# A change to a kernel

A Trainium2 kernel in raw Bass. Each change is traced through the code before it is run; then its result is given, and at the end why.

## The inputs

From the reference program:

~~~python
D_MODEL = 2048
BATCH = 1
SEQ = 256
DEPTH = 1
CHUNK = 64
Q_BLOCK = 128
ATTN_WIDTH = D_MODEL // 2
SSM_WIDTH = D_MODEL - ATTN_WIDTH
N_HEADS = 8
HEAD_DIM = ATTN_WIDTH // (2 * N_HEADS)
V_DIM = 2 * HEAD_DIM
ROT_DIM = HEAD_DIM // 4
ROPE_THETA = 500000.0
SSM_GROUP = 16
N_SSM_GROUPS = SSM_WIDTH // SSM_GROUP
SSM_STATE = 64
D_FF = 256 * ((8 * D_MODEL // 3 + 255) // 256)
IN_COLS = 3 * ATTN_WIDTH + SSM_WIDTH
N_MOD = 9
EPS = 1e-6
NEG_INF = -1e30
kernel_name = "hymba_diffattn_s5_macaron_block"
~~~

The reference program's inputs, by name, type and shape:

~~~text
x: float32 [1, 256, 2048]
c: float32 [1, 2048]
positions: int32 [1, 256]
w_ada: float32 [1, 2048, 18432]
b_ada: float32 [1, 18432]
ffn1_norm: float32 [1, 2048]
ffn1_w1: float32 [1, 2048, 5632]
ffn1_w3: float32 [1, 2048, 5632]
ffn1_w2: float32 [1, 5632, 2048]
mix_norm: float32 [1, 2048]
w_in: float32 [1, 2048, 4096]
q_norm: float32 [1, 64]
k_norm: float32 [1, 64]
lambda_q1: float32 [1, 64]
lambda_k1: float32 [1, 64]
lambda_q2: float32 [1, 64]
lambda_k2: float32 [1, 64]
attn_subln: float32 [1, 128]
ssm_a_re: float32 [1, 64, 64]
ssm_a_im: float32 [1, 64, 64]
ssm_log_dt: float32 [1, 64]
ssm_b_re: float32 [1, 64, 64, 16]
ssm_b_im: float32 [1, 64, 64, 16]
ssm_c_re: float32 [1, 64, 16, 64]
ssm_c_im: float32 [1, 64, 16, 64]
ssm_d: float32 [1, 64, 16]
w_glu: float32 [1, 1024, 1024]
b_glu: float32 [1, 1024]
ssm_out_norm: float32 [1, 1024]
w_out: float32 [1, 2048, 2048]
ffn2_norm: float32 [1, 2048]
ffn2_w1: float32 [1, 2048, 5632]
ffn2_w3: float32 [1, 2048, 5632]
ffn2_w2: float32 [1, 5632, 2048]
~~~

## The kernel

This version passes the check below. Parts that the changes do not touch are left out, as marked.

~~~python
from contextlib import ExitStack
import numpy as np
import concourse.bass as bass
from concourse import mybir
F32 = mybir.dt.float32
F32R = mybir.dt.float32r
I32 = mybir.dt.int32
ACT = mybir.ActivationFunctionType
ALU = mybir.AluOpType
AX = mybir.AxisListType
P = 128
D = 2048
T = 256
TT = T // P
KD = D // P
NB = 512
F = 5632
THIRDS = (4, 4, 3)
AW = 1024
# ... lines 20 to 25 stand in the diff
NT = GROUPS * ST // P
EPS = 1e-6
LAM_INIT = 0.8 - 0.6
NEG = -1e30
# ... lines 30 to 35 left out
INV_FREQ = [float(v) for v in (np.float32(500000.0) ** (-np.arange(0, 16, 2, dtype=np.float32) / np.float32(16)))]
SIN_SCALE = float(np.nextafter(np.float32(TWO_PI), np.float32(0)))
FFN_QUADS = sum(8 * n + 4 * n for n in THIRDS)
Q_FFN1 = 0
Q_WIN = FFN_QUADS
Q_GLU = Q_WIN + 32
Q_OUT = Q_GLU + 4
Q_FFN2 = Q_OUT + 16
FFN_PAIRS = sum(n + 2 for n in THIRDS)
J_FFN1 = 0
# ... lines 46 to 71 stand in the diff
          ssm_c_im, ssm_d, w_glu, b_glu, ssm_out_norm, w_out,
          ffn2_norm, ffn2_w1, ffn2_w3, ffn2_w2, out):
    ctx = ExitStack()
    with ctx:
        def sb(name, shape, dt=F32):
            return ctx.enter_context(nc.sbuf_tensor(name, [P] + shape, dt))
        def overlay(first, *specs):
            with ExitStack() as s:
                if first:
                    s.enter_context(nc.sbuf_tensor(f"skip_{specs[0][0]}", [P, first // 4], F32))
                return [s.enter_context(nc.sbuf_tensor(n, [P] + shape, dt)) for n, shape, dt in specs]
        def sem(name):
            return ctx.enter_context(nc.semaphore(name))
        X = sb("X", [TT, D])
# ... lines 86 to 92 left out
        ident = sb("ident", [P])
        ones = sb("ones", [P])
        iota_t = sb("iota_t", [T])
        cols = sb("cols", [328])
# ... lines 97 to 105 left out
        half_pi = sb("half_pi", [1])
        magic = sb("magic", [2])
# ... lines 108 to 118 stand in the diff
        gt_hi, gt_lo, s1, g, ada, acc, gate = overlay(
            0, ("gt_hi", [16, T], F32R), ("gt_lo", [16, T], F32R), ("s1", [TT, NB], F32),
# ... lines 121 to 126 left out
        v_tok, ao, u_tok, q_tok, k_tok, ut = overlay(
# ... lines 128 to 130 left out
        late_cs, late_zin = overlay(8 * K, ("late_cs", [2, T], F32), ("late_zin", [2, T], F32))
        kp0, xx0, yy0, nf, ab, cs3, zin0, zz, back = overlay(
# ... lines 133 to 152 stand in the diff
        acc_b = ps("acc_b", 2)
        tr = ps("tr", 2)
        misc = ps("misc", 2)
        pairs = [acc_a, acc_b]
# ... lines 157 to 160 left out
        quads_used = sem("quads_used")
        job_read = [sem("job_a_read"), sem("job_b_read")]
# ... lines 163 to 165 left out
        tr_written = sem("tr_written")
        tr_hi = sem("tr_hi")
        tr_free = sem("tr_free")
        gate_diag = sem("gate_diag")
        gate_bcast = sem("gate_bcast")
        gate_saved = sem("gate_saved")
        x_added = sem("x_added")
# ... lines 173 to 182 left out
        ssum = sem("ssum")
# ... lines 184 to 189 left out
        rms_in = sem("rms_in")
        rms_out = sem("rms_out")
        mix_in = sem("mix_in")
        mix2_in = sem("mix2_in")
# ... lines 194 to 199 left out
        zin_ready = sem("zin_ready")
        scanned = sem("scanned")
# ... lines 202 to 207 stand in the diff
        mx_ready = sem("mx_ready")
        p_ready = sem("p_ready")
        a_ready = sem("a_ready")
        at_ready = sem("at_ready")
        o_ready = sem("o_ready")
        o_read = sem("o_read")
        ang_ready = sem("ang_ready")
        trig_ready = sem("trig_ready")
        lam_in = sem("lam_in")
        lam_ex = sem("lam_ex")
        ao_ready = sem("ao_ready")
        yg_ready = sem("yg_ready")
        ysum_ready = sem("ysum_ready")
        sig_ready = sem("sig_ready")
        y2_ready = sem("y2_ready")
        C_ARE, C_AIM, C_LDT = 0, 32, 64
        C_COND, C_N1, C_N2, C_N3, C_OUTN, C_SUBLN = 96, 112, 128, 144, 160, 168
# ... lines 225 to 229 left out
        win_v, glu_v, wout_v = wv(w_in), wv(w_glu), wv(w_out)
# ... lines 231 to 233 left out
        def cols512(v, k, n):
            return v[:, 4 * k:4 * k + 4, bass.ds(n * NB, NB)]
# ... lines 236 to 259 left out
            return []
# ... lines 261 to 266 stand in the diff
            return range((s - FIRST_STEP) * NT // (32 - FIRST_STEP), (s + 1 - FIRST_STEP) * NT // (32 - FIRST_STEP))
        block = ctx.enter_context(nc.Block())
        @block.sync
        def _(sp):
            def load_quad(q, di, src):
                if q >= 4 or not isinstance(di, int):
                    sp.wait_ge(split, q - 3 + di)
                sp.dma_start(raw[:, q % 4], src).then_inc(raw_landed[q % 4], 16)
            def load_ada(b, db, k):
                if 4 * b + k >= 2:
                    sp.wait_ge(ada_fma, 4 * (4 * b + k) - 4 + 16 * db)
# ... lines 278 to 307 left out
            def ffn(layer, q0, j0, t0, w1, w3, w2):
                for t, (blk, n, qu, qd, _, _) in enumerate(thirds(q0, j0, t0)):
                    def up(i):
                        for s in range(8):
                            load_quad(qu + s, 8 * i, cols512((w1, w3)[s // 4], s % 4, blk + i))
                            if layer == 1:
# ... lines 314 to 320 stand in the diff
                        load_quad(qd + s, 0, cols512(w2[:, 4 * blk:4 * (blk + n)], s % n, s // n))
# ... lines 322 to 324 left out
            for s in range(32):
                load_quad(Q_WIN + s, 0, cols512(win_v, s % 4, WIN_JOBS[s // 4]))
                if s == 4:
                    sp.wait_ge(tr_free, T_H2 + 8)
                    sp.dma_start(dskip[:], ssm_d.rearrange("a g c -> a (g c)").to_broadcast([P, SW]))\
# ... lines 330 to 335 stand in the diff
                                 allow_slow_non_contiguous=True).then_inc(mix2_in, 16)
# ... lines 337 to 346 stand in the diff
                sp.dma_start(out_v[:, :, n * NB:(n + 1) * NB], X[:, :, n * NB:(n + 1) * NB]).then_inc(out_done, 16)
            sp.wait_ge(out_done, 64)
        @block.scalar
        def _(act):
            def round_quad(q, di):
                act.wait_ge(raw_landed[q % 4], 16 * (q // 4 + 1) + 4 * di)
                if q >= 2 or not isinstance(di, int):
                    act.wait_ge(quads_used, q - 1 + di)
                nc.scalar.activation(w_hi[:, q % 2], raw[:, q % 4], ACT.Copy).then_inc(rounded, 1)
# ... lines 356 to 358 left out
            def h_norm(base, x_ready_n):
                if x_ready_n:
                    act.wait_ge(x_added, x_ready_n)
                else:
                    act.wait_ge(x_in, 16)
                for t in range(TT):
                    nc.scalar.activation(xs[:, t], X[:, t], ACT.Square, accum_out=ssq[:, t:t + 1]).then_inc(ssum, 1)
            def hi_scaled(bank, m, hi, k0, scale, bias):
                act.wait_ge(tr_written, bank + 1)
                for kk in range(2):
                    k = 2 * m + kk
                    last = nc.scalar.activation(hi[:, k0 + k], tr[:, bank % 2, kk * T:(kk + 1) * T], ACT.Identity,
                                                bias=bias(k), scale=scale(k))
                last.then_inc(tr_hi, 1)
            def hi_plain(bank, dst):
                act.wait_ge(tr_written, bank + 1)
                nc.scalar.activation(dst, tr[:, bank % 2], ACT.Copy).then_inc(tr_hi, 1)
# ... lines 376 to 383 left out
            def save_gate(gg, n):
                act.wait_ge(gate_bcast, gg + 1)
                nc.scalar.activation(gate[:, n * NB:(n + 1) * NB], misc[:, 1], ACT.Copy).then_inc(gate_saved, 1)
# ... lines 387 to 418 left out
            def copy_bank(bank, dst):
                act.wait_ge(tr_written, bank + 1)
                nc.scalar.activation(dst, tr[:, bank % 2], ACT.Copy).then_inc(tr_free, 1)
# ... lines 422 to 473 left out
            def cos_sin(r):
# ... lines 475 to 482 left out
                nc.scalar.activation(cs[r % 4][:, 1], nf[:, r % 2], ACT.Sin, scale=-SIN_SCALE)
# ... lines 484 to 492 stand in the diff
                    for m in range(4):
                        copy_bank(T_U + m, ut[:, 2 * m:2 * m + 2].rearrange("p k t -> p (k t)"))
# ... lines 495 to 502 left out
                for r in tile_steps(s - 1):
                    if r + 2 < NT:
# ... lines 505 to 547 stand in the diff
        def _(dve):
            chain = [0]
            rms = [0]
            v = nc.vector
            def link(ins):
                chain[0] += 1
                ins.then_inc(dve_c, 1)
                dve.wait_ge(dve_c, chain[0])
            def split_quad(q, di):
                dve.wait_ge(rounded, q + 1 + di)
                if q >= 2 or not isinstance(di, int):
                    dve.wait_ge(quads_used, q - 1 + di)
                v.tensor_tensor(w_lo[:, q % 2], raw[:, q % 4], w_hi[:, q % 2].bitcast(F32), ALU.subtract)\
                    .then_inc(split, 1)
# ... lines 562 to 583 left out
            def inv_rms(ins):
                ins.then_inc(rms_in, 1)
                rms[0] += 1
                dve.wait_ge(rms_out, rms[0])
            def h_norm(ss0, dst, src):
                for t in range(TT):
                    rms[0] += 1
                    dve.wait_ge(rms_out, rms[0])
                    v.tensor_scalar(dst[:, t], src[:, t], rstd[:, t:t + 1], None, ALU.mult).then_inc(xs_ready, 1)
            def lo_scaled(bank, m, hi, lo, k0, scale, bias, tmp):
                dve.wait_ge(tr_hi, hi_count(bank) + 1)
                for kk in range(2):
                    k = 2 * m + kk
                    ins = v.tensor_scalar(tmp[:, m % 2, kk * T:(kk + 1) * T], tr[:, bank % 2, kk * T:(kk + 1) * T],
                                          scale(k), bias(k), ALU.mult, ALU.add)
                link(ins)
                v.tensor_tensor(lo[:, k0 + 2 * m:k0 + 2 * m + 2].rearrange("p k t -> p (k t)"), tmp[:, m % 2],
                                hi[:, k0 + 2 * m:k0 + 2 * m + 2].rearrange("p k t -> p (k t)").bitcast(F32),
                                ALU.subtract).then_inc(tr_free, 1)
# ... lines 603 to 609 left out
            def lo_gt(bank, dk, b):
                dve.wait_ge(tr_hi, hi_count(bank[0]) + b + 1 + bank[1])
                dst = bass.ds(4 * dk + 2 * b, 2)
                v.tensor_tensor(gt_lo[:, dst].rearrange("p k t -> p (k t)"), tr[:, b],
                                gt_hi[:, dst].rearrange("p k t -> p (k t)").bitcast(F32), ALU.subtract)\
                    .then_inc(tr_free, 1)
            def add_x(pair, pi, job_quads, n, gsem):
                dve.wait_ge(quads_used, job_quads)
                if gsem is not None:
                    dve.wait_ge(gate_saved, gsem)
                for t in range(TT):
                    ins = v.tensor_tensor(g[:, t], pairs[pair][:, t], gate[:, n * NB:(n + 1) * NB], ALU.mult)
                ins.then_inc(job_read[pair], 1)
                dve.wait_ge(job_read[pair], pi + 1)
                for t in range(TT):
                    xn = X[:, t, n * NB:(n + 1) * NB]
                    v.tensor_tensor(xn, xn, g[:, t], ALU.add).then_inc(x_added, 1)
# ... lines 627 to 631 left out
            def ffn(layer, q0, j0, t0):
                for t, (blk, n, qu, qd, jp, tb) in enumerate(thirds(q0, j0, t0)):
# ... lines 634 to 666 left out
                            ada_quad(ADA_DOWN1[s // 8], 0, s % 4, s // 8)
# ... lines 668 to 673 stand in the diff
                          small[64:96, 24:26].unsqueeze(2).to_broadcast([32, 2, ST])).then_inc(dt_spread, 1)
# ... lines 675 to 784 left out
            def add_du(hf):
                dve.wait_ge(y_done, 16 * hf + 16)
                dve.wait_ge(u_scaled, 1)
                for t in range(TT):
                    dst = u_tok[:, t, hf * NB:(hf + 1) * NB]
# ... lines 790 to 796 stand in the diff
                        ins = v.tensor_scalar(ang[:, 2, t, f:f + 1], posf[:, t:t + 1], INV_FREQ[f], None, ALU.mult)
                link(ins)
# ... lines 799 to 805 left out
                v.tensor_scalar(ang[:, 0], ang[:, 0], 0.5, -0.5, ALU.min, ALU.max).then_inc(ang_ready, 1)
                link(v.tensor_scalar(posi[:], posi[:], 6, None, ALU.arith_shift_right))
                link(v.tensor_scalar(posr[:], posr[:], 6, None, ALU.arith_shift_right))
# ... lines 809 to 815 stand in the diff
                v.tensor_reduce(small[:, 0:1], lamv[:, 0], AX.X, ALU.add)
                v.tensor_reduce(small[:, 1:2], lamv[:, 2], AX.X, ALU.add).then_inc(lam_in, 1)
                dve.wait_ge(lam_ex, 1)
                link(v.tensor_tensor(small[:, 4:5], small[:, 3:4], small[:, 2:3], ALU.subtract))
                link(v.tensor_scalar(small[:, 4:5], small[:, 4:5], LAM_INIT, None, ALU.subtract))
# ... lines 821 to 832 stand in the diff
                    if r + 1 < NT:
# ... lines 834 to 836 left out
                        scan_input(r + 1)
# ... lines 838 to 928 stand in the diff
            ffn(2, Q_FFN2, J_FFN2, T_FFN2)
        @block.gpsimd
        def _(pool):
            g_ = nc.gpsimd
            chain = [0]
            rms = [0]
            def link(ins):
                chain[0] += 1
                ins.then_inc(pool_c, 1)
                pool.wait_ge(pool_c, chain[0])
# ... lines 939 to 945 stand in the diff
            def gate_groups(sub):
                pool.wait_ge(gate_cols, sub + 1)
                for n in range(4):
# ... lines 949 to 951 left out
                    for j in range(4):
# ... lines 953 to 959 stand in the diff
            g_.memset(ones[:], 1.0).then_inc(const_ready, 1)
            g_.memset(bpad_re[:], 0.0).then_inc(b_pad, 1)
            g_.memset(bpad_im[:], 0.0).then_inc(b_pad, 1)
# ... lines 963 to 980 left out
            pool.wait_ge(tr_written, T_U + 4)
            for t in range(TT):
                ins = g_.tensor_tensor(u_tok[:, t], u_tok[:, t], dskip[:], ALU.mult)
            ins.then_inc(u_scaled, 1)
            phase(2)
            for r in range(NT):
                if r + 3 < NT:
                    phase(r + 3)
                bk = back[:, r % 2]
# ... lines 990 to 1001 stand in the diff
        def _(pe):
            mm = nc.tensor.matmul
            def quad(q, di, hi, lo, k0, pair, start, stop, middle=None):
# ... lines 1005 to 1026 left out
            def rows_to_cols(bank0, n, tok, xs_n, srcsem):
                pe.wait_ge(srcsem, xs_n)
                for m in range(n):
                    transposes(bank0 + m, 0, (bank0 + m) % 2,
                               lambda kk, t: tok[:, t, (2 * m + kk) * P:(2 * m + kk + 1) * P])
# ... lines 1032 to 1041 left out
            def spread_gate(gg):
                pe.wait_ge(gate_diag, gg + 1)
                if gg:
                    pe.wait_ge(gate_saved, gg)
                mm(misc[:, 1], ones[:], diag[:], start=True, stop=True).then_inc(gate_bcast, 1)
# ... lines 1047 to 1130 left out
            for s in range(32):
# ... lines 1132 to 1146 left out
                if s == 8:
                    rows_to_cols(T_U, 4, u_tok, J_WIN + 1, job_read[1])
                    pe.wait_ge(tr_free, T_U + 4)
                    drive(0)
                    drive(1)
# ... lines 1152 to 1189 stand in the diff
                    pe.wait_ge(job_read[j], J_GLU)
# ... lines 1191 to 1205 stand in the diff
        "q_norm", "k_norm", "lambda_q1", "lambda_k1", "lambda_q2", "lambda_k2", "attn_subln", "ssm_a_re", "ssm_a_im",
        "ssm_log_dt", "ssm_b_re", "ssm_b_im", "ssm_c_re", "ssm_c_im", "ssm_d", "w_glu", "b_glu", "ssm_out_norm",
# ... lines 1208 to 1223 left out
~~~

## The check

Each version is built for the chip and then run in the instruction-level simulator with its race detector on. The run must end, and the outputs must be finite and agree with the reference within bounds. A version can fail by a data race, a semaphore race, a deadlock, NaN or inf, wrong values, a read of memory that it has not written, or a refusal by the build. The simulator fills memory that was never written with NaN and refuses most reads of bytes that still belong to an earlier tile. The race detector takes semaphore waits and drains, with what follows from them, as order. Queue order serves between TensorE's matmuls and transposes, except in the row-tile case below; on another engine it does not order a compute instruction's write after an earlier compute instruction's read, whatever the distance. It also counts as data races, when nothing orders them, two engines on one PSUM bank and 32-partition quadrant, reads included; two matmuls from different row tiles of one tiling mode into one bank and quadrant; and two Pool instructions in which different Q7 cores both read or both write the same 16 partitions, the cores being counted from each operand's start partition. A wait on an engine's compute instruction covers its earlier compute instructions. Most reads of SBUF or PSUM bytes last written under another tensor's name are refused, padding included.

## Change 1, to the kernel above

~~~diff
--- before.py
+++ after.py
@@ -20,6 +20,7 @@
 SW = 1024
 HEADS = 8
 HD = 64
+ROT = 16
 GROUPS = 64
 GC = 16
 ST = 64
@@ -46,26 +47,31 @@
 J_WIN = FFN_PAIRS
 J_GLU = J_WIN + 4
 J_OUT = J_GLU + 1
-J_FFN2 = J_OUT + 2
+J_FFN2 = J_OUT + 4
 T_H1 = 0
 T_FFN1 = 8
 T_H2 = T_FFN1 + 2 * sum(THIRDS)
 T_U = T_H2 + 8
-T_QK = T_U + 4
+T_YG = T_U + 4
+T_QK = T_YG + 4
 T_A = T_QK + 8
-T_AO = T_A + 16
-T_YG = T_AO + 4
-T_Y2 = T_YG + 4
-T_H3 = T_Y2 + 4
+A_FIRST = 4
+T_Y2 = T_A + A_FIRST
+T_A2 = T_Y2 + 4
+T_AO = T_A2 + 2 * HEADS - A_FIRST
+T_H3 = T_AO + 4
 T_FFN2 = T_H3 + 8
 FIRST_STEP = 10
 XA_OUT = 24
-XA_FFN2 = XA_OUT + 8
+XA_FFN2 = XA_OUT + 16
 SSM_RD = 2
 SSM_NF = 11
 SMALL_IN = 16 * 17
 def hi_count(bank):
-    return bank if bank < T_U else bank - (T_AO - T_U)
+    plain = ((T_U, 4), (T_QK, 8), (T_A, A_FIRST), (T_A2, 2 * HEADS - A_FIRST))
+    return bank - sum(n for start, n in plain if start < bank)
+def a_bank(i):
+    return T_A + i if i < A_FIRST else T_A2 + i - A_FIRST
 def build(nc, x, c, positions, w_ada, b_ada, ffn1_norm, ffn1_w1, ffn1_w3, ffn1_w2,
           mix_norm, w_in, q_norm, k_norm, lambda_q1, lambda_k1, lambda_q2, lambda_k2,
           attn_subln, ssm_a_re, ssm_a_im, ssm_log_dt, ssm_b_re, ssm_b_im, ssm_c_re,
@@ -108,11 +114,14 @@
         ssq = sb("ssq", [TT])
         rstd = sb("rstd", [TT])
         diag = sb("diag", [NB])
-        small = sb("small", [64])
-        qkn = sb("qkn", [2, HD])
+        small = sb("small", [112])
+        rope_g = sb("rope_g", [2, 4, TT, 8])
+        gain_col = sb("gain_col", [2])
         cs_pos = sb("cs_pos", [2, TT, 8])
-        mask = diag[:].rearrange("p (t k) -> p t k", t=TT)
-        qt, kt = overlay(0, ("qt", [8, T], F32), ("kt", [8, T], F32))
+        early_mask = diag[:].rearrange("p (t k) -> p t k", t=TT)
+        (qt,) = overlay(0, ("qt", [8, T], F32))
+        (qk_ss,) = overlay(8 * 1024, ("qk_ss", [64], F32))
+        (kt,) = overlay(16 * 1024, ("kt", [8, T], F32))
         h_hi = sb("h_hi", [KD, T], F32R)
         h_lo = sb("h_lo", [KD, T], F32R)
         K = 1024
@@ -133,20 +142,25 @@
             48 * K, ("kp0", [T], F32), ("xx0", [T], F32), ("yy0", [T], F32),
             ("nf", [2, T], F32), ("ab", [T], F32), ("cs3", [3, 2, T], F32), ("zin0", [2, T], F32),
             ("zz", [2, T], F32), ("back", [2, 2, 2, T], F32))
-        posi, posr, lamv, posf, chunk_c, chunk_r, ang = overlay(
+        posi, posr, lamv, posf, chunk_c, chunk_r, ang, qkn = overlay(
             12 * K, ("posi", [TT], I32), ("posr", [T], I32), ("lamv", [4, HD], F32), ("posf", [TT], F32),
-            ("chunk_c", [TT], F32), ("chunk_r", [T], F32), ("ang", [4, TT, 8], F32))
+            ("chunk_c", [TT], F32), ("chunk_r", [T], F32), ("ang", [4, TT, 8], F32), ("qkn", [2, HD], F32))
         (yy1,) = overlay(2 * K, ("yy1", [T], F32))
         kp1, xx1 = overlay(6 * K, ("kp1", [T], F32), ("xx1", [T], F32))
         parts = [(kp0, xx0, yy0), (kp1, xx1, yy1)]
         cs = [cs3[:, 0], cs3[:, 1], cs3[:, 2], late_cs[:]]
         zin = [zin0[:], late_zin[:]]
-        sq, rope_t, sm, pr, aw, at = overlay(
-            48 * K, ("sq", [AW], F32), ("rope_t", [4, 256], F32), ("sm", [2, T], F32), ("pr", [2, T], F32),
-            ("aw", [2, T], F32), ("at", [2, T], F32))
-        yt_hi, yt_lo = overlay(24 * K, ("yt_hi", [8, T], F32R), ("yt_lo", [8, T], F32R))
-        bglu_b, gsig = overlay(48 * K, ("bglu_b", [SW], F32), ("gsig", [TT, NB], F32))
-        (ev_tmp,) = overlay(56 * K, ("ev_tmp", [2, NB], F32))
+        (sq,) = overlay(8 * K, ("sq", [TT, AW], F32))
+        (yt_hi,) = overlay(40 * K, ("yt_hi", [8, T], F32R))
+        (yt_lo,) = overlay(48 * K, ("yt_lo", [8, T], F32R))
+        (y_sq,) = overlay(40 * K, ("y_sq", [TT, SW], F32))
+        ev_tmp, gsig0, mask, rope_t, bglu_b = overlay(
+            48 * K, ("ev_tmp", [2, NB], F32), ("gsig0", [TT, NB], F32), ("mask", [TT, T], F32),
+            ("rope_t", [4, P], F32), ("bglu_b", [SW], F32))
+        gsig = [gsig0, g]
+        sm, pr, aw, at = overlay(
+            24 * K, ("sm", [2, 2, T], F32), ("pr", [2, 2, T], F32), ("aw", [2, T], F32), ("at", [2, T], F32))
+        (o_sq,) = overlay(58 * K, ("o_sq", [2, P], F32))
         def ps(name, n):
             return ctx.enter_context(nc.psum_tensor(name, [P, n, NB], F32))
         acc_a = ps("acc_a", 2)
@@ -202,6 +216,10 @@
         prods = sem("prods")
         s_ready = sem("s_ready")
         y_done = sem("y_done")
+        gain_ones = sem("gain_ones")
+        mask_moved = sem("mask_moved")
+        sq_ready = sem("sq_ready")
+        sq_read = sem("sq_read")
         qk_ready = sem("qk_ready")
         sc_ready = sem("sc_ready")
         sc_read = sem("sc_read")
@@ -261,6 +279,10 @@
         ADA_UP1 = [8, 18, 26]
         ADA_DOWN1 = [16, 17]
         ADA_UP2 = 32
+        def attention_steps(s):
+            return [A_FIRST + 2 * s, A_FIRST + 2 * s + 1] if A_FIRST + 2 * s < 2 * HEADS else []
+        def stat(i):
+            return small[:, 96 + 8 * (i % 2):104 + 8 * (i % 2)]
         def tile_steps(s):
             if s < FIRST_STEP:
                 return []
@@ -314,7 +336,7 @@
                                 load_ada(ADA_UP1[t] + s // 4, 2 * i, s % 4)
                             elif t == 0 and s < 4:
                                 if s == 0 and isinstance(i, int):
-                                    sp.wait_ge(x_added, XA_OUT + 8)
+                                    sp.wait_ge(x_added, XA_FFN2)
                                 load_ada(ADA_UP2, i, s)
                     looped(sp, n, up)
                     for s in range(4 * n):
@@ -330,6 +352,11 @@
                         .then_inc(mix_in, 16)
                     sp.dma_start(qkn[:, 0], q_norm.to_broadcast([P, HD])).then_inc(mix2_in, 16)
                     sp.dma_start(qkn[:, 1], k_norm.to_broadcast([P, HD])).then_inc(mix2_in, 16)
+                    sp.wait_ge(gain_ones, 1)
+                    for w, gain in enumerate((q_norm, k_norm)):
+                        for p0 in (ROT, HD + ROT):
+                            sp.dma_start(gain_col[p0:p0 + HD - ROT, w:w + 1],
+                                         gain[:, ROT:HD].rearrange("a d -> d a")).then_inc(mix2_in, 16)
                     for i, v in enumerate((lambda_q1, lambda_k1, lambda_q2, lambda_k2)):
                         sp.dma_start(lamv[:, i], v.to_broadcast([P, HD])).then_inc(mix2_in, 16)
                     sp.dma_start(posi[:], positions.rearrange("a (t p) -> p (a t)", p=P),
@@ -337,10 +364,10 @@
                     sp.dma_start(posr[:], positions.to_broadcast([P, T])).then_inc(mix2_in, 16)
             for s in range(4):
                 load_quad(Q_GLU + s, 0, cols512(glu_v, s % 2, s // 2))
-            sp.wait_ge(ao_ready, 1)
+            sp.wait_ge(ysum_ready, 2)
             sp.dma_start(bglu_b[:], b_glu.to_broadcast([P, SW])).then_inc(mix2_in, 16)
             for s in range(16):
-                load_quad(Q_OUT + s, 0, cols512(wout_v, s % 4, s // 4))
+                load_quad(Q_OUT + s, 0, cols512(wout_v, 2 * (1 - s // 8) + s % 2, s // 2 % 4))
             ffn(2, Q_FFN2, J_FFN2, T_FFN2, w1b, w3b, w2b)
             for n in range(4):
                 sp.wait_ge(x_added, XA_FFN2 + 16 + 2 * n + 2)
@@ -484,9 +511,12 @@
                 act.wait_ge(act_c, steps[0])
                 nc.scalar.activation(cs[r % 4][:, 0], ab[:], ACT.Sin, scale=-SIN_SCALE, bias=half_pi[:, 0:1])\
                     .then_inc(cs_ready, 1)
+            def gelu(hf):
+                act.wait_ge(ysum_ready, hf + 1)
+                yv = u_tok[:, :, hf * NB:(hf + 1) * NB]
+                nc.scalar.activation(yv, yv, ACT.Gelu_apprx_tanh).then_inc(yg_ready, 1)
             for s in range(33):
-                if s < 32:
-                    round_quad(Q_WIN + s, 0)
+                round_quad(Q_WIN + s, 0)
                 if s % 4 == 1 and s > 4:
                     save_proj(s // 4 - 1)
                 if s == 9:
@@ -505,43 +535,88 @@
                         cos_sin(r + 2)
                     if r + 4 < NT:
                         phase_parts(r + 4)
+                    if r == 20:
+                        gelu(0)
+            round_quad(Q_GLU + 1, 0)
             save_proj(7)
+            gelu(1)
+            nc.scalar.activation(mask[:], early_mask, ACT.Copy).then_inc(mask_moved, 1)
+            def squares(w, tok):
+                for t in range(TT):
+                    if w:
+                        act.wait_ge(sq_read, t + 1)
+                    nc.scalar.activation(sq[:, t], tok[:, t], ACT.Square).then_inc(sq_ready, 1)
+            squares(0, q_tok)
+            for m in range(4):
+                hi_plain(T_YG + m, yt_hi[:, 2 * m:2 * m + 2].rearrange("p k t -> p (k t)"))
+            squares(1, k_tok)
+            def sigmoid(j):
+                act.wait_ge(job_read[j], J_GLU + 1)
+                nc.scalar.activation(gsig[j][:], gsig[j][:], ACT.Sigmoid).then_inc(sig_ready, 1)
+            round_quad(Q_GLU + 2, 0)
+            save_gate(4, 0)
+            round_quad(Q_GLU + 3, 0)
+            save_gate(5, 1)
+            sigmoid(0)
+            round_quad(Q_OUT, 0)
+            save_gate(6, 2)
+            save_gate(7, 3)
+            round_quad(Q_OUT + 1, 0)
             for m in range(8):
-                copy_bank(T_QK + m, (qt, kt)[m // 4][:, 2 * (m % 4):2 * (m % 4) + 2].rearrange("p k t -> p (k t)"))
-            for i in range(2 * HEADS):
+                bank, w = T_QK + m, m // 4
+                act.wait_ge(tr_written, bank + 1)
+                nc.scalar.activation((qt, kt)[w][:, 2 * (m % 4):2 * (m % 4) + 2].rearrange("p k t -> p (k t)"),
+                                     tr[:, bank % 2], ACT.Copy, scale=gain_col[:, w:w + 1]).then_inc(tr_free, 1)
+            sigmoid(1)
+            def exps(i):
                 act.wait_ge(mx_ready, i + 1)
+                st = stat(i)
                 for cc in range(2):
-                    nc.scalar.activation(pr[:, cc], sm[:, cc], ACT.Exp, bias=small[:, 8 + cc:9 + cc],
-                                         accum_out=small[:, 10 + cc:11 + cc]).then_inc(p_ready, 1)
-                act.wait_ge(tr_written, T_A + i + 1)
+                    last = nc.scalar.activation(pr[:, i % 2, cc], sm[:, i % 2, cc], ACT.Exp, bias=st[:, cc:cc + 1],
+                                                accum_out=st[:, 2 + cc:3 + cc])
+                last.then_inc(p_ready, 1)
+            def output(i):
+                h, t = i // 2, i % 2
+                act.wait_ge(o_ready, i + 1)
+                nc.scalar.activation(o_sq[:, i % 2], tr[:, i % 2, T:T + P], ACT.Square,
+                                     accum_out=small[:, 32 + 8 * t + h:33 + 8 * t + h])
+                nc.scalar.activation(ao[:, t, h * P:(h + 1) * P], tr[:, i % 2, T:T + P], ACT.Copy).then_inc(tr_free, 1)
+            def attend(i):
+                if i + 1 < 2 * HEADS:
+                    exps(i + 1)
+                act.wait_ge(tr_written, a_bank(i) + 1)
                 if i >= 2:
                     act.wait_ge(o_ready, i - 1)
-                nc.scalar.activation(at[:, i % 2], tr[:, i % 2, 0:T], ACT.Copy).then_inc(tr_free, 1)
+                nc.scalar.activation(at[:, i % 2], tr[:, i % 2, 0:T], ACT.Copy).then_inc(at_ready, 1)
+                if i not in (0, A_FIRST):
+                    output(i - 1)
+            exps(0)
+            for i in range(A_FIRST):
+                attend(i)
+                if i == 0:
+                    act.wait_ge(y2_ready, 2)
+                    for t in range(TT):
+                        nc.scalar.activation(y_sq[:, t], u_tok[:, t], ACT.Square, accum_out=ssq[:, t:t + 1])\
+                            .then_inc(ssum, 1)
+            output(A_FIRST - 1)
+            for m in range(4):
+                hi_scaled(T_Y2 + m, m, h_hi, 8, lambda k: cols[:, C_OUTN + k:C_OUTN + k + 1],
+                          lambda k: small[:, 20:21])
+            for s in range(8):
+                if s:
+                    round_quad(Q_OUT + s + 1, 0)
+                for i in attention_steps(s):
+                    attend(i)
+                if attention_steps(s) and attention_steps(s)[-1] == 2 * HEADS - 1:
+                    output(2 * HEADS - 1)
             for m in range(4):
                 bank = T_AO + m
                 act.wait_ge(tr_written, bank + 1)
                 nc.scalar.activation(h_hi[:, 2 * m:2 * m + 2].rearrange("p k t -> p (k t)"), tr[:, bank % 2], ACT.Copy,
                                      scale=small[:, 16:17]).then_inc(tr_hi, 1)
-            act.wait_ge(ysum_ready, 2)
-            nc.scalar.activation(u_tok[:], u_tok[:], ACT.Gelu_apprx_tanh).then_inc(yg_ready, 1)
-            for m in range(4):
-                hi_plain(T_YG + m, yt_hi[:, 2 * m:2 * m + 2].rearrange("p k t -> p (k t)"))
-            for s in range(4):
-                round_quad(Q_GLU + s, 0)
-            for j in range(2):
-                act.wait_ge(job_read[j], J_GLU + 1)
-                nc.scalar.activation(gsig[:], gsig[:], ACT.Sigmoid).then_inc(sig_ready, 1)
-            act.wait_ge(y2_ready, 2)
-            for t in range(TT):
-                nc.scalar.activation(ao[:, t], u_tok[:, t], ACT.Square, accum_out=ssq[:, t:t + 1]).then_inc(ssum, 1)
-            for m in range(4):
-                hi_scaled(T_Y2 + m, m, h_hi, 8, lambda k: cols[:, C_OUTN + k:C_OUTN + k + 1],
-                          lambda k: small[:, 20:21])
-            for s in range(16):
+            for s in range(9, 16):
                 round_quad(Q_OUT + s, 0)
-                if s % 4 == 1:
-                    save_gate(4 + s // 4, s // 4)
-            h_norm(2, XA_OUT + 8)
+            h_norm(2, XA_FFN2)
             h_make(2, T_H3)
             ffn(2, Q_FFN2, J_FFN2, T_FFN2)
         @block.vector
@@ -668,6 +743,7 @@
                     add_x(1, jp + n + 1, qd + 4 * n, 3, ((0, 8)[layer - 1] + 4) if t == 0 else None)
             v.memset(half_pi[:], float(np.pi / 2))
             v.memset(magic[:, 0:1], MAGIC)
+            v.memset(gain_col[:], 1.0).then_inc(gain_ones, 1)
             v.memset(magic[:, 1:2], -MAGIC)
             dve.wait_ge(small_in, SMALL_IN)
             v.tensor_copy(rows[64:96, 0].rearrange("p (g s) -> p g s", g=2),
@@ -790,7 +866,7 @@
                     ins = v.tensor_tensor(dst, tr[:, t], dst, ALU.add)
                 ins.then_inc(ysum_ready, 1)
             def prepare_attention():
-                dve.wait_ge(mix2_in, 16 * 8)
+                dve.wait_ge(mix2_in, 16 * 12)
                 link(v.tensor_copy(posf[:], posi[:]))
                 for t in range(TT):
                     for f in range(8):
@@ -809,7 +885,7 @@
                 v.tensor_copy(chunk_c[:], posi[:])
                 link(v.tensor_copy(chunk_r[:], posr[:]))
                 for t in range(TT):
-                    ins = v.tensor_scalar(mask[:, t], chunk_r[:], chunk_c[:, t:t + 1], NEG, ALU.is_gt, ALU.mult)
+                    ins = v.tensor_scalar(early_mask[:, t], chunk_r[:], chunk_c[:, t:t + 1], NEG, ALU.is_gt, ALU.mult)
                 link(ins)
                 v.tensor_tensor(lamv[:, 0], lamv[:, 0], lamv[:, 1], ALU.mult)
                 link(v.tensor_tensor(lamv[:, 2], lamv[:, 2], lamv[:, 3], ALU.mult))
@@ -821,12 +897,17 @@
                 link(v.tensor_scalar(small[:, 16:17], cols[:, C_SUBLN:C_SUBLN + 1], 1.0 - LAM_INIT, None, ALU.mult))
                 link(v.memset(small[:, 20:21], 0.0))
             for s in range(33):
-                if s < 32:
-                    split_quad(Q_WIN + s, 0)
+                split_quad(Q_WIN + s, 0)
                 if s == 6:
                     prepare_attention()
                 if s == FIRST_STEP:
                     dve.wait_ge(trig_ready, 1)
+                    for w in range(2):
+                        for e, (fn, half) in enumerate(((0, 0), (1, 1), (1, 0), (0, 1))):
+                            ins = v.tensor_tensor(rope_g[:, w, e], cs_pos[:, fn],
+                                                  qkn[:, w, 8 * half:8 * half + 8].unsqueeze(1).to_broadcast([P, TT, 8]),
+                                                  ALU.mult)
+                    link(ins)
                     turn(0)
                     scan_input(0)
                 for r in tile_steps(s - 1):
@@ -838,91 +919,116 @@
                     turn_back(r)
                     if r == 17:
                         add_du(0)
+            split_quad(Q_GLU + 1, 0)
             add_du(1)
-            dve.wait_ge(job_read[0], J_WIN + 4)
-            dve.wait_ge(job_read[1], J_WIN + 4)
-            dve.wait_ge(trig_ready, 1)
-            for w, tok in ((0, q_tok), (1, k_tok)):
+            ss = qk_ss[:].rearrange("p (w t h) -> p w t h", w=2, t=TT)
+            def sum_squares(w):
                 for t in range(TT):
-                    link(v.tensor_tensor(sq[:], tok[:, t], tok[:, t], ALU.mult))
-                    ss = small[:, 32:48]
-                    inv_rms(v.tensor_reduce(ss, sq[:].rearrange("p (h d) -> p h d", d=HD), AX.X, ALU.add))
+                    dve.wait_ge(sq_ready, 2 * w + t + 1)
+                    v.tensor_reduce(ss[:, w, t], sq[:, t].rearrange("p (h d) -> p h d", d=HD), AX.X, ALU.add)\
+                        .then_inc(sq_read, 1)
+            def rotate(w, tok):
+                rms[0] += 1
+                dve.wait_ge(rms_out, rms[0])
+                for t in range(TT):
                     tv = tok[:, t].rearrange("p (h d) -> p h d", d=HD)
-                    link(v.tensor_tensor(tv, tv, ss.unsqueeze(2).to_broadcast([P, 16, HD]), ALU.mult))
-                    link(v.tensor_tensor(tv, tv, qkn[:, w].unsqueeze(1).to_broadcast([P, 16, HD]), ALU.mult))
-                    cb = cs_pos[:, 0, t].unsqueeze(1).to_broadcast([P, 16, 8])
-                    sb_ = cs_pos[:, 1, t].unsqueeze(1).to_broadcast([P, 16, 8])
+                    link(v.tensor_tensor(tv, tv, ss[:, w, t].unsqueeze(2).to_broadcast([P, 16, HD]), ALU.mult))
                     x1, x2 = tv[:, :, 0:8], tv[:, :, 8:16]
-                    rt = [rope_t[:, i, 0:128].rearrange("p (h d) -> p h d", d=8) for i in range(4)]
-                    v.tensor_tensor(rt[0], x1, cb, ALU.mult)
-                    v.tensor_tensor(rt[1], x2, sb_, ALU.mult)
-                    v.tensor_tensor(rt[2], x1, sb_, ALU.mult)
-                    link(v.tensor_tensor(rt[3], x2, cb, ALU.mult))
+                    rt = [rope_t[:, i].rearrange("p (h d) -> p h d", d=8) for i in range(4)]
+                    for e, xe in enumerate((x1, x2, x1, x2)):
+                        tab = rope_g[:, w, e, t].unsqueeze(1).to_broadcast([P, 16, 8])
+                        ins = v.tensor_tensor(rt[e], xe, tab, ALU.mult)
+                    link(ins)
                     v.tensor_tensor(x1, rt[0], rt[1], ALU.subtract)
-                    link(v.tensor_tensor(x2, rt[2], rt[3], ALU.add))
-                v.memset(small[:, 21:22], 0.0).then_inc(qk_ready, 1)
-            def out_head(i):
-                dve.wait_ge(o_ready, i + 1)
-                v.tensor_copy(ao[:, i % 2, (i // 2) * P:(i // 2 + 1) * P], misc[:, i % 2, 0:P]).then_inc(o_read, 1)
-            for i in range(2 * HEADS):
-                h, t = i // 2, i % 2
-                dve.wait_ge(sc_ready, i + 1)
-                if i:
-                    dve.wait_ge(p_ready, 2 * i)
-                for cc in range(2):
-                    ins = v.scalar_tensor_tensor(sm[:, cc], pairs[i % 2][:, cc, 0:T], HD ** -0.5, mask[:, t],
-                                                 ALU.mult, ALU.add)
-                ins.then_inc(sc_read, 1)
-                dve.wait_ge(sc_read, i + 1)
-                link(v.tensor_reduce(small[:, 8:10], sm[:], AX.X, ALU.max))
-                v.tensor_scalar(small[:, 8:10], small[:, 8:10], -1.0, None, ALU.mult).then_inc(mx_ready, 1)
-                if i >= 1:
-                    out_head(i - 1)
-                dve.wait_ge(p_ready, 2 * i + 2)
-                link(v.reciprocal(small[:, 12:14], small[:, 10:12]))
-                link(v.tensor_tensor(small[:, 13:14], small[:, 13:14], small[:, 4:5], ALU.mult))
-                if i >= 2:
-                    dve.wait_ge(tr_written, T_A + i - 1)
-                link(v.tensor_scalar(aw[:, i % 2], pr[:, 0], small[:, 12:13], None, ALU.mult))
-                v.scalar_tensor_tensor(aw[:, i % 2], pr[:, 1], small[:, 13:14], aw[:, i % 2], ALU.mult, ALU.add)\
-                    .then_inc(a_ready, 1)
-            out_head(2 * HEADS - 1)
-            dve.wait_ge(o_read, 2 * HEADS)
-            for t in range(TT):
-                link(v.tensor_tensor(sq[:], ao[:, t], ao[:, t], ALU.mult))
-                ss = small[:, 32:40]
-                inv_rms(v.tensor_reduce(ss, sq[:].rearrange("p (h d) -> p h d", d=P), AX.X, ALU.add))
-                av = ao[:, t].rearrange("p (h d) -> p h d", d=P)
-                ins = v.tensor_tensor(av, av, ss.unsqueeze(2).to_broadcast([P, 8, P]), ALU.mult)
-            ins.then_inc(ao_ready, 1)
-            for m in range(4):
-                lo_scaled(T_AO + m, m, h_hi, h_lo, 0, lambda k: small[:, 16:17], lambda k: small[:, 20:21], ev_tmp)
+                    ins = v.tensor_tensor(x2, rt[2], rt[3], ALU.add)
+                    if t == 0:
+                        link(ins)
+                ins.then_inc(qk_ready, 1)
             for m in range(4):
                 lo_plain(T_YG + m, yt_hi[:, 2 * m:2 * m + 2].rearrange("p k t -> p (k t)"),
                          yt_lo[:, 2 * m:2 * m + 2].rearrange("p k t -> p (k t)"))
-            for s in range(4):
-                split_quad(Q_GLU + s, 0)
-            dve.wait_ge(mix2_in, 16 * 9)
-            for j in range(2):
-                dve.wait_ge(quads_used, Q_GLU + 2 * j + 2)
+            sum_squares(0)
+            split_quad(Q_GLU + 2, 0)
+            rotate(0, q_tok)
+            sum_squares(1)
+            split_quad(Q_GLU + 3, 0)
+            dve.wait_ge(job_read[1], J_WIN + 4)
+            rotate(1, k_tok)
+            def glu_sum(j):
+                dve.wait_ge(quads_used, Q_GLU + 4)
                 if j:
-                    dve.wait_ge(y2_ready, j)
+                    dve.wait_ge(tr_written, T_QK + 8)
                 for t in range(TT):
-                    ins = v.tensor_tensor(gsig[:, t], pairs[j][:, t], bglu_b[:, j * NB:(j + 1) * NB], ALU.add)
+                    ins = v.tensor_tensor(gsig[j][:, t], pairs[j][:, t], bglu_b[:, j * NB:(j + 1) * NB], ALU.add)
                 ins.then_inc(job_read[j], 1)
+            def glu_gate(j):
                 dve.wait_ge(sig_ready, j + 1)
                 yv = u_tok[:, :, j * NB:(j + 1) * NB]
-                v.tensor_tensor(yv, yv, gsig[:], ALU.mult).then_inc(y2_ready, 1)
-            h_norm(4, u_tok, u_tok)
+                v.tensor_tensor(yv, yv, gsig[j][:], ALU.mult).then_inc(y2_ready, 1)
+            dve.wait_ge(mix2_in, 16 * 13)
+            glu_sum(0)
+            glu_sum(1)
+            split_quad(Q_OUT, 0)
+            split_quad(Q_OUT + 1, 0)
+            glu_gate(0)
+            def maxima(i):
+                st = stat(i)
+                dve.wait_ge(sc_ready, i + 1)
+                if i >= 2:
+                    dve.wait_ge(p_ready, i - 1)
+                for cc in range(2):
+                    ins = v.scalar_tensor_tensor(sm[:, i % 2, cc], misc[:, i % 2, cc * T:(cc + 1) * T], HD ** -0.5,
+                                                 mask[:, i % 2], ALU.mult, ALU.add)
+                ins.then_inc(sc_read, 1)
+                dve.wait_ge(sc_read, i + 1)
+                link(v.tensor_reduce(st[:, 6:8], sm[:, i % 2], AX.X, ALU.max))
+                v.tensor_scalar(st[:, 0:2], st[:, 6:8], -1.0, None, ALU.mult).then_inc(mx_ready, 1)
+            def attend(i):
+                if i + 1 < 2 * HEADS:
+                    maxima(i + 1)
+                st = stat(i)
+                dve.wait_ge(p_ready, i + 1)
+                link(v.reciprocal(st[:, 4:6], st[:, 2:4]))
+                if i >= 2:
+                    dve.wait_ge(tr_written, a_bank(i - 2) + 1)
+                link(v.tensor_tensor(st[:, 5:6], st[:, 5:6], small[:, 4:5], ALU.mult))
+                link(v.tensor_scalar(aw[:, i % 2], pr[:, i % 2, 0], st[:, 4:5], None, ALU.mult))
+                v.scalar_tensor_tensor(aw[:, i % 2], pr[:, i % 2, 1], st[:, 5:6], aw[:, i % 2], ALU.mult, ALU.add)\
+                    .then_inc(a_ready, 1)
+            dve.wait_ge(mask_moved, 1)
+            maxima(0)
+            glu_gate(1)
+            for i in range(A_FIRST):
+                attend(i)
+                if i == 1:
+                    h_norm(4, u_tok, u_tok)
             for m in range(4):
                 lo_scaled(T_Y2 + m, m, h_hi, h_lo, 8, lambda k: cols[:, C_OUTN + k:C_OUTN + k + 1],
                           lambda k: small[:, 20:21], ev_tmp)
-            for s in range(16):
+            def out_sum(hj):
+                add_x(hj % 2, J_OUT + hj // 2, Q_OUT + 2 * hj + 2, hj % 4, 8 if hj < 4 else None)
+            for s in range(8):
+                if s:
+                    split_quad(Q_OUT + s + 1, 0)
+                if s % 2 == 0 and s:
+                    out_sum(s // 2 - 1)
+                for i in attention_steps(s):
+                    attend(i)
+            rms[0] += 1
+            dve.wait_ge(rms_out, rms[0])
+            for t in range(TT):
+                av = ao[:, t].rearrange("p (h d) -> p h d", d=P)
+                ins = v.tensor_tensor(av, av, small[:, 32 + 8 * t:40 + 8 * t].unsqueeze(2).to_broadcast([P, 8, P]),
+                                      ALU.mult)
+            ins.then_inc(ao_ready, 1)
+            out_sum(3)
+            for m in range(4):
+                lo_scaled(T_AO + m, m, h_hi, h_lo, 0, lambda k: small[:, 16:17], lambda k: small[:, 20:21], ev_tmp)
+            for s in range(9, 16):
                 split_quad(Q_OUT + s, 0)
-                if s % 4 == 0 and s:
-                    j = s // 4 - 1
-                    add_x(j % 2, J_OUT + j // 2, Q_OUT + 4 * j + 4, j, 4 + j + 1)
-            add_x(1, J_OUT + 1, Q_OUT + 16, 3, 8)
+                if s % 2 == 0:
+                    out_sum(s // 2 - 1)
+            out_sum(7)
             coefficients(2, C_N3)
             h_norm(6, xs, X)
             h_make(T_H3)
@@ -939,7 +1045,7 @@
             def inv_rms(ready, n, dst, src, width):
                 pool.wait_ge(ready, n)
                 link(g_.tensor_scalar(dst, src, 1.0 / width, EPS, ALU.mult, ALU.add))
-                g_.tensor_tensor(dst, dst, small[:, 48:48 + dst.shape[-1]], ALU.pow).then_inc(rms_out, 1)
+                g_.tensor_tensor(dst, dst, small[:, 64:64 + dst.shape[-1]], ALU.pow).then_inc(rms_out, 1)
             def h_norm(ss0, width):
                 for t in range(TT):
                     inv_rms(ssum, ss0 + t + 1, rstd[:, t:t + 1], ssq[:, t:t + 1], width)
@@ -953,7 +1059,7 @@
                         k = 4 * n + j
                         ins = g_.tensor_scalar(diag[:, j * P:(j + 1) * P], ident[:], gate_col[:, k:k + 1], None, ALU.mult)
                     ins.then_inc(gate_diag, 1)
-            g_.memset(small[:, 48:64], -0.5)
+            g_.memset(small[:, 64:96], -0.5)
             link(g_.memset(ident[:], 0.0))
             link(g_.affine_select(out=ident[:], in_=ident[:], compare_op=ALU.not_equal, fill=1.0, base=0,
                                   pattern=[[-1, P]], channel_multiplier=1))
@@ -990,12 +1096,12 @@
                 pool.wait_ge(prods, r + 1)
                 g_.tensor_tensor(bk[:, 0, 0], bk[:, 0, 0], bk[:, 0, 1], ALU.subtract)
                 g_.tensor_tensor(bk[:, 1, 0], bk[:, 1, 0], bk[:, 1, 1], ALU.add).then_inc(s_ready, 1)
-            for i in range(4):
-                inv_rms(rms_in, i + 1, small[:, 32:48], small[:, 32:48], HD)
-            for i in range(2):
-                inv_rms(rms_in, 5 + i, small[:, 32:40], small[:, 32:40], P)
+            pool.wait_ge(mask_moved, 1)
+            for w in range(2):
+                inv_rms(sq_read, 2 * w + 2, qk_ss[:, 32 * w:32 * w + 32], qk_ss[:, 32 * w:32 * w + 32], HD)
+            gate_groups(1)
             h_norm(4, SW)
-            gate_groups(1)
+            inv_rms(tr_free, T_AO, small[:, 32:48], small[:, 32:48], P)
             h_norm(6, D)
             gate_groups(2)
         @block.tensor
@@ -1152,38 +1258,7 @@
                 if len(steps) > 1:
                     read_out(steps[0])
             read_out(NT - 1)
-            pe.wait_ge(ysum_ready, 2)
-            rows_to_cols(T_QK, 4, q_tok, 1, qk_ready)
-            rows_to_cols(T_QK + 4, 4, k_tok, 2, qk_ready)
-            pe.wait_ge(tr_free, T_QK + 8)
-            def scores(i):
-                h, t = i // 2, i % 2
-                if i >= 2:
-                    pe.wait_ge(sc_read, i - 1)
-                for cc in range(2):
-                    c0 = HD * cc
-                    last = mm(pairs[i % 2][:, cc, 0:T], qt[c0:c0 + HD, h, t * P:(t + 1) * P], kt[c0:c0 + HD, h],
-                              start=True, stop=True, tile_position=(c0, 0))
-                last.then_inc(sc_ready, 1)
-            scores(0)
-            for i in range(2 * HEADS):
-                if i + 1 < 2 * HEADS:
-                    scores(i + 1)
-                h, b = i // 2, (T_A + i) % 2
-                pe.wait_ge(a_ready, i + 1)
-                pe.wait_ge(tr_free, T_A + i - 1)
-                for kk in range(2):
-                    last = nc.tensor.transpose(tr[:, b, kk * P:(kk + 1) * P], aw[:, i % 2, kk * P:(kk + 1) * P], ident[:])
-                last.then_inc(tr_written, 1)
-                pe.wait_ge(tr_free, T_A + i + 1)
-                if i >= 2:
-                    pe.wait_ge(o_read, i - 1)
-                for kk in range(2):
-                    last = mm(misc[:, i % 2, 0:P], at[:, i % 2, kk * P:(kk + 1) * P],
-                              v_tok[:, kk, h * P:(h + 1) * P], start=(kk == 0), stop=(kk == 1))
-                last.then_inc(o_ready, 1)
-            rows_to_cols(T_AO, 4, ao, 1, ao_ready)
-            rows_to_cols(T_YG, 4, u_tok, 1, yg_ready)
+            rows_to_cols(T_YG, 4, u_tok, 2, yg_ready)
             for s in range(4):
                 j, k = s // 2, s % 2
                 if k == 0:
@@ -1191,15 +1266,62 @@
                 if j == 0:
                     pe.wait_ge(tr_free, T_YG + 2 * k + 2)
                 quad(Q_GLU + s, 0, yt_hi, yt_lo, 4 * k, j, k == 0, k == 1)
+                spread_gate(4 + s)
+            rows_to_cols(T_QK, 4, q_tok, 1, qk_ready)
+            rows_to_cols(T_QK + 4, 4, k_tok, 2, qk_ready)
+            pe.wait_ge(tr_free, T_QK + 8)
+            pe.wait_ge(gate_saved, 8)
+            def scores(i):
+                h, t = i // 2, i % 2
+                if i >= 2:
+                    pe.wait_ge(sc_read, i - 1)
+                for cc in range(2):
+                    c0 = HD * cc
+                    last = mm(misc[:, i % 2, cc * T:(cc + 1) * T], qt[c0:c0 + HD, h, t * P:(t + 1) * P],
+                              kt[c0:c0 + HD, h], start=True, stop=True, tile_position=(c0, 0))
+                last.then_inc(sc_ready, 1)
+            def heads_out(i):
+                pe.wait_ge(at_ready, i + 1)
+                for kk in range(2):
+                    last = mm(tr[:, i % 2, T:T + P], at[:, i % 2, kk * P:(kk + 1) * P],
+                              v_tok[:, kk, (i // 2) * P:(i // 2 + 1) * P], start=(kk == 0), stop=(kk == 1))
+                last.then_inc(o_ready, 1)
+            def attend(i):
+                if i + 2 < 2 * HEADS:
+                    scores(i + 2)
+                pe.wait_ge(a_ready, i + 1)
+                pe.wait_ge(tr_free, a_bank(i) if i == A_FIRST else a_bank(i) - 1)
+                for kk in range(2):
+                    last = nc.tensor.transpose(tr[:, i % 2, kk * P:(kk + 1) * P], aw[:, i % 2, kk * P:(kk + 1) * P],
+                                               ident[:])
+                last.then_inc(tr_written, 1)
+                if i not in (0, A_FIRST):
+                    heads_out(i - 1)
+            scores(0)
+            scores(1)
+            for i in range(A_FIRST):
+                attend(i)
+            heads_out(A_FIRST - 1)
+            pe.wait_ge(tr_free, T_Y2)
             rows_to_cols(T_Y2, 4, u_tok, 6, xs_ready)
             for s in range(16):
-                j, k = s // 4, s % 4
-                if k == 0:
-                    pe.wait_ge(job_read[j % 2], J_OUT + j // 2)
-                    spread_gate(4 + j)
-                if j == 0 and k >= 2:
-                    pe.wait_ge(tr_free, T_Y2 + 2 * (k - 2) + 2)
-                quad(Q_OUT + s, 0, h_hi, h_lo, 4 * k, j % 2, k == 0, k == 3)
+                hj, k = s // 2, 2 * (1 - s // 8) + s % 2
+                if s % 2 == 0:
+                    pe.wait_ge(job_read[hj % 2], J_OUT + hj // 2)
+                if hj == 0:
+                    pe.wait_ge(tr_free, T_Y2 + 2 * s + 2)
+                if hj == 4:
+                    pe.wait_ge(tr_free, T_AO + 2 * (s - 8) + 2)
+                steps = attention_steps(s)
+                quad(Q_OUT + s, 0, h_hi, h_lo, 4 * k, hj % 2, s % 2 == 0, s % 2 == 1,
+                     (lambda: attend(steps[0])) if steps else None)
+                if steps:
+                    attend(steps[1])
+                    if steps[1] == 2 * HEADS - 1:
+                        heads_out(steps[1])
+                if s == 7:
+                    pe.wait_ge(tr_free, T_AO)
+                    rows_to_cols(T_AO, 4, ao, 1, ao_ready)
             rows_to_cols(T_H3, 8, xs, 8, xs_ready)
             ffn(2, Q_FFN2, J_FFN2, T_FFN2)
 _INS = ["x", "c", "positions", "w_ada", "b_ada", "ffn1_norm", "ffn1_w1", "ffn1_w3", "ffn1_w2", "mix_norm", "w_in",
~~~

### Trace

1. The diff, in order.
- Constants: `J_FFN2`, `XA_FFN2` grow. `T_YG` and `T_Y2` move before and into the attention banks. `hi_count` is rewritten and `a_bank` added.
- SBUF: `small` grows to 112. `rope_g`, `gain_col` are new. `kt` moves, `qk_ss`, `y_sq` and `o_sq` are new, `qkn` becomes an overlay, and `sq`, `yt_*`, `gsig`, `mask`, `sm`, `pr`, `aw`, `at` are re-laid.
- Semaphores: `gain_ones`, `mask_moved`, `sq_ready`, `sq_read` are new.
- SP: four `gain_col` loads, a changed `bglu_b` wait, and `w_out` in two halves.
- ACT and DVE: GLU and attention are reordered, attention is pipelined, and `output(i)` reads heads from `tr`.
- Pool: `small[:, 64:96]` holds -0.5, and gates come earlier.
- PE: GLU comes first, scores go to `misc`, head outputs go to `tr`, and the output product runs in halves around attention.

2. Bank numbers. The tile counts sum to 11, so `T_H2`=30, `T_U`=38, `T_YG`=42, `T_QK`=46, `T_A`=54, `T_Y2`=58, `T_A2`=62, `T_AO`=74, `T_H3`=78. All are even, so `i % 2` equals the bank parity. `hi_count(58)` subtracts 4+8+4, giving 42. By hand, `tr_hi` is 38 before U and gains 4 from YG, giving 42. `hi_count(74)` is 74-28=46, again right.

3. Does `tr_free` mix ACT and DVE increments? Output(3) brings it to 58, and the four Y2 frees by DVE bring it to 62. PE's attend(4) waits `a_bank(4)`=62, because `i == A_FIRST` drops the minus one. ACT's output(4) needs `heads_out(4)`, which comes after that. For i=6 the wait is 63, which is output(4), the previous user of bank 0. At i=15 it is 72, reached by outputs 4 to 13. That closes.

4. Does GLU deadlock against the gates? PE runs quad `Q_GLU`, then waits `gate_diag` 5. Pool reaches `gate_groups(1)` after `sq_read` 4, which DVE gives in `sum_squares(1)`. DVE first needs `split_quad(Q_GLU + 2)`, which needs only `quads_used` at `Q_GLU + 1`, already given by quad 0. ACT's `squares(1)` waits `sq_read` 1 and 2 from `sum_squares(0)`. No cycle appears in the printed lines. `rms_out` is consumed as rotate, rotate, two for norm(4), then ao, which is Pool's order too.

5. `mix2_in`: two `qkn`, four `gain_col`, four `lamv`, `posi` and `posr` make 12, and `bglu_b` makes 13. The waits are 16*12 and 16*13. The memset of `gain_col` precedes its loads by `sp.wait_ge(gain_ones, 1)`. ACT's read follows DVE's `mix2_in` wait through `qk_ready` and `tr_written`. The loads are [48, 1] without `allow_slow_non_contiguous`; the last dimension has one element. Whether a builder check objects is not shown, so nothing rests on it.

6. SBUF reuse. `sm` at 24K to 28K, `pr` to 32K, `aw` to 34K and `at` to 36K clear `g`, placed after 16K+16K+4K at 36K. `gsig0` at 52K lies on `yt_lo` (48K to 56K), but `glu_sum(0)` waits `quads_used` at `Q_GLU + 4`, so PE has finished reading it. `glu_sum(1)` writes `g` after `tr_written` `T_QK + 8`. `o_sq` lies on `rope_t`, whose last read precedes `qk_ready` 2, which PE awaits before the transposes that lead to any output. The offsets of `v_tok` and its neighbours are left out, so their overlaps are not decided here.

7. `rope_t` is rewritten in `rotate(1)` after reads in `rotate(0)` on the same engine. Its `rms_out` wait follows Pool's wait on `sq_read` 4, incremented by a DVE reduce issued after those reads. A wait on an engine's compute instruction covers its earlier compute instructions, so this is ordered.

8. Scores. The removed line wrote `pairs[i % 2][:, cc, 0:T]`, where `cc` selected one of two banks. The new line is `mm(misc[:, i % 2, cc * T:(cc + 1) * T], qt[c0:c0 + HD, ...], kt[c0:c0 + HD, h], ..., tile_position=(c0, 0))`.
- `misc = ps("misc", 2)` is [P, 2, 512] fp32, and 512*4 bytes is one 2 KiB bank per middle index.
- For i=0: cc=0 writes bank 0, columns 0 to 255, from row tile 0. cc=1 writes bank 0, columns 256 to 511, from row tile 64.
- For i=1 the same pair of row tiles meets in bank 1.
- Both outputs cover partitions 0 to 127, so all four quadrants are shared.

9. Does anything order the two? The inner loop holds only the two `mm` calls, and `last.then_inc(sc_ready, 1)` follows. The `sc_read` wait stands before the loop and applies only from i=2; it orders pairs, not the two members of a pair. Queue order on TensorE does not serve across row tiles in this check. The Trainium skill's PSUM page says two TensorE writes from different row tiles of one tiling mode into one bank and quadrant raise a collision. It says so for a bank and quadrant, so disjoint columns do not help. Both matmuls contract 64 rows into 128 columns, hence one tiling mode.

10. The remaining PSUM users. `heads_out(i)` writes `tr[:, i % 2, T:T + P]` after `at_ready` i+1, hence after ACT's copy from that bank, and uses full rows. Gate broadcasts leave `misc` before `pe.wait_ge(gate_saved, 8)`. DVE's `maxima` reads bank `i % 2` after `sc_ready`, and PE rewrites it after `sc_read`. These close.

11. Output halves. `add_x` gets pair `hj % 2`, count `J_OUT + hj // 2` and quads `Q_OUT + 2*hj + 2`; eight calls raise `x_added` by 16, matching `XA_FFN2`. The last call, hj=7, waits `Q_OUT + 16`. Between calls, links or the `quads_used` chain through a later split cover the reuse of `g`.

12. Weighing. The pair in `scores` is unordered on every schedule and first met at `scores(0)`, before any attention value is used. Its columns are disjoint, so values alone may look right, but the detector should report a PSUM conflict. A build objection to the `gain_col` loads is only possible. The forecast is a data race.

Verdict before the run: it fails with a data race (chance of passing: 4 in 100).

### Result

The version failed with a data race.

~~~text
PsumBankConflict: PSUM bank conflict (core 0): PE WRITE(misc) and the earlier PE WRITE(misc) both use PSUM bank 6, partitions 0-31, and nothing orders them: the earlier instruction is PE instruction #4741 and engine PE is only synchronized with PE instructions through #4740. PSUM collision: two Tensor Engine matmuls from different row tiles (stationary operands at SBUF partitions 0 and 64, tiling mode 64x128) write the same PSUM bank quadrant (partitions 0-127 and 0-127) without ordering. The PE array runs different row tiles of one tiling mode concurrently; on trn2 this is NRT error 1004 (PSUM_COLLISION) at 4 or more fp32 columns per matmul and silently wrong sums at 1-2 columns.
Prior Instruction I-11695 :  PE Matmult wait:S[gate_saved]>=8 out=[dt.float32@misc_set:[[1024, 128], [1, 256]]] in=[dt.float32@kt_set:[[2048, 64], [1, 256]], dt.float32@qt_set:[[2048, 64], [1, 128]]] start_tensor_calc=True stop_tensor_calc=True tile_size=(64, 128) tile_position=(0, 0) 
Current Instruction I-11696 :  PE Matmult out=[dt.float32@misc_set+256:[[1024, 128], [1, 256]]] in=[dt.float32@kt_set+131072:[[2048, 64], [1, 256]], dt.float32@qt_set+131072:[[2048, 64], [1, 128]]] start_tensor_calc=True stop_tensor_calc=True tile_size=(64, 128) tile_position=(64, 0)  update:S[sc_ready]++1
~~~

## Trying a fix

Steps 8 and 9 of the trace found this fault. The prior instruction is the `cc` = 0 matmul at `misc_set`, tile (0, 0); the current one is `cc` = 1 at `misc_set+256`, tile (64, 0). Both use bank 6, and only a completion wait between them is missing.

~~~diff
--- before.py
+++ after.py
@@ -222,4 +222,5 @@
         sq_read = sem("sq_read")
         qk_ready = sem("qk_ready")
+        sc_first = sem("sc_first")
         sc_ready = sem("sc_ready")
         sc_read = sem("sc_read")
@@ -1280,4 +1281,7 @@
                     last = mm(misc[:, i % 2, cc * T:(cc + 1) * T], qt[c0:c0 + HD, h, t * P:(t + 1) * P],
                               kt[c0:c0 + HD, h], start=True, stop=True, tile_position=(c0, 0))
+                    if cc == 0:
+                        last.then_inc(sc_first, 1)
+                        pe.wait_ge(sc_first, i + 1)
                 last.then_inc(sc_ready, 1)
             def heads_out(i):
~~~

Each `cc` = 1 matmul now starts after the `cc` = 0 matmul of its pair has completed. Pairs that share a bank remain ordered by `sc_read`, and neighbouring pairs keep separate banks. `sc_first` rises once per call in the order 0 to 15, and its wait depends only on the matmul just issued, so it adds no cycle. It takes one more semaphore. The main risk is a later fault in attention or in left-out overlay offsets that the first stop concealed. Chance of passing: 70 in 100.

The patched version failed with a data race.

~~~text
RaceCondition: Single-core race (core 0)
WRITE(g) without proper synchronization with prior op READ(g) which is DVE instruction #1446, but this WRITE is only synchronized with DVE instructions through #1445.
Prior Instruction I-6233 : DVE TensorTensor wait:S[job_a_read]>=24 out=[dt.float32@X_set+1024:[[4096, 128], [1, 512]]] in=[dt.float32@X_set+1024:[[4096, 128], [1, 512]], dt.float32@g_set:[[1024, 128], [1, 512]]] op=AluOpType.add  update:S[x_added]++1
Current Instruction I-6243 : DVE TensorTensor wait:S[gate_saved]>=8 out=[dt.float32@g_set:[[1024, 128], [1, 512]]] in=[dt.float32@acc_b_set:[[1024, 128], [1, 512]], dt.float32@gate_set+1536:[[2048, 128], [1, 512]]] op=AluOpType.mult 
~~~

### A second try, on top of the first

The first fault is gone, and another that it hid now shows. The prior read of `g` belongs to `out_sum(2)`: `job_a_read` at 24 is `J_OUT + 2`, and `X_set+1024` is `n` = 2, `t` = 0. The current write starts `out_sum(3)`, with `acc_b_set` and `gate_set+1536`. The change left no `attend` after `out_sum(2)`. Only the split of `Q_OUT + 8` and the `ao` scaling stand between, without a link. The `rms_out` wait follows ACT's `output`, and `quads_used` at `Q_OUT + 8` needs only splits through `Q_OUT + 7`, issued before `out_sum(2)`. Step 11 of the trace wrongly closed this gap. A repair must wait for the preceding adds before rewriting `g`. Two increments per call put `x_added` at `XA_OUT + 2 * hj` on entry, so one wait in `out_sum` covers every call.

~~~diff
--- before.py
+++ after.py
@@ -1008,4 +1008,5 @@
                           lambda k: small[:, 20:21], ev_tmp)
             def out_sum(hj):
+                dve.wait_ge(x_added, XA_OUT + 2 * hj)
                 add_x(hj % 2, J_OUT + hj // 2, Q_OUT + 2 * hj + 2, hj % 4, 8 if hj < 4 else None)
             for s in range(8):
~~~

Before `out_sum(3)` the new wait is for 24 + 6 = 30, reached by the second add of `out_sum(2)`, so both reads of `g` precede the write. For `hj` = 0 the wait is 24, already given by the first feed-forward layer. Every counted increment is an earlier DVE instruction, so no cycle arises. Later `out_sum` calls are also covered. The remaining risk lies in the attention half of the output product and the second feed-forward layer, not yet reached. Chance of passing: 80 in 100.

The patched version passed the check.

The pass confirms both waits together. The `x_added` wait was not run without the other, and the patched version was not run on a chip. It cures both faults. It gives up the overlap of the two row tiles within a pair, while `scores` still runs two steps ahead, which is one head, since `h` is `i // 2`. By the code, `out_sum(3)` is the one call that needed the new wait, and for the other calls it repeats an order already there.

## Why change 1 failed

The Trainium skill's PSUM page decides the first fault: TensorE writes from different row tiles of one tiling mode may not meet unordered in one bank and quadrant, and disjoint columns do not help. Before the change, `pairs[i % 2][:, cc, 0:T]` gave each half its own bank. A chip would be harmed too: the page gives error 1004 at 4 or more fp32 columns per matmul, and these write 256.

The second fault falls under the check's rule for the Vector engine: queue order does not place a write after an earlier read. Before the change, each later `add_x` of the output product waited for quads whose splits were issued after the previous `add_x`, so `quads_used` carried the order. The change issues the splits of the first half one quad earlier, and that carried order is lost. Links from `attend` replace it up to `out_sum(2)`, but not before `out_sum(3)`.

The trace in hindsight. The forecast was right. Steps 8 and 9 decided it.

Step 4, "needs only `quads_used`", is false: `split_quad` also waits `rounded`. ACT's `round_quad(Q_GLU + 2, 0)` follows `squares(1)`, whose `sq_read` waits `sum_squares(0)` already meets, so no cycle follows.

Step 11, "cover the reuse of `g`", is false between `out_sum(2)` and `out_sum(3)`, as the run of the first try showed. `attention_steps` ends at s=5, so the links it counted on are absent there, and the split it counted on came before `out_sum(2)`. The trace missed this race; with the wait in `out_sum` the patched version passed.

Step 6 left the `v_tok` overlaps to unprinted lines; the patched version keeps those overlays and passed. Step 5's builder doubt is settled: the failing version was built and reached the simulator, and the patched version keeps the same `gain_col` loads.

To carry over. When row-tiled matmuls of one tiling mode move from separate PSUM banks into column halves of one bank and quadrant, check that a wait or an explicit drain places the second after the first's completion, since queue order does not serve across row tiles there. When splits are issued earlier or work between two users of a scratch tile moves away, recount which wait still orders the rewrite after the last read.
